# A change to a kernel

A Trainium2 kernel in raw Bass. Each change is traced through the code before it is run; then its result is given, and at the end why.

## The inputs

From the reference program:

~~~python
D_MODEL = 1024
BATCH = 1
SEQ = 2048
DEPTH = 1
DEC_BATCH = 1
DEC_SEQ = 64
PAST_LEN = 1024
CHUNK = 64
D_MIX = D_MODEL
D_CONV = D_MIX // 2
CONV_GROUPS = 8
CONV_W = 3
D_GLA = D_MIX - D_CONV
N_HEADS = 4
HEAD_V = D_GLA // N_HEADS
HEAD_K = HEAD_V // 2
D_QK = N_HEADS * HEAD_K
GATE_RANK = 16
GATE_TAU = 16.0
D_FF = 2816
FFN_CONV_W = 3
EPS = 1e-6
D_IN_PROJ = 3 * D_CONV + 2 * D_QK + D_GLA + GATE_RANK + D_GLA
SPLITS = list(np.cumsum([D_CONV, D_CONV, D_CONV, D_QK, D_QK, D_GLA, GATE_RANK])[:].tolist())
kernel_name = "hybrid_conv_gla_streaming_encoder_step"
_drawn_inputs = setup_inputs
def setup_inputs(seed: int = 0) -> dict:
    key = jax.random.key(seed)
    ks = jax.random.split(key, 20)
    f32 = jnp.float32
    nrm = lambda k, s, sc: jax.random.normal(k, s, f32) * sc
    return {
        "x_prompt": nrm(ks[0], (BATCH, SEQ, D_MODEL), 1.0),
        "x_sample": nrm(ks[1], (DEC_BATCH, DEC_SEQ, D_MODEL), 1.0),
        "state_conv": nrm(ks[2], (DEPTH, DEC_BATCH, CONV_W - 1, D_CONV), 1.0),
        "state_gla": nrm(ks[3], (DEPTH, DEC_BATCH, N_HEADS, HEAD_K, HEAD_V), 1.0),
        "state_ffn_conv": nrm(ks[4], (DEPTH, DEC_BATCH, FFN_CONV_W - 1, 2 * D_FF), 1.0),
        "w_in": nrm(ks[5], (DEPTH, D_MODEL, D_IN_PROJ), D_MODEL ** -0.5),
        "w_alpha": nrm(ks[6], (DEPTH, GATE_RANK, D_QK), GATE_RANK ** -0.5),
        "b_alpha": nrm(ks[7], (DEPTH, D_QK), 0.01),
        "conv_w": nrm(ks[8], (DEPTH, CONV_W, D_CONV), CONV_W ** -0.5),
        "g_conv": 1.0 + nrm(ks[9], (DEPTH, D_CONV), 0.02),
        "g_gla": 1.0 + nrm(ks[10], (DEPTH, HEAD_V), 0.02),
        "w_out": nrm(ks[11], (DEPTH, D_MIX, D_MODEL), D_MIX ** -0.5),
        "norm1": 1.0 + nrm(ks[12], (DEPTH, D_MODEL), 0.02),
        "norm2": 1.0 + nrm(ks[13], (DEPTH, D_MODEL), 0.02),
        "w_up": nrm(ks[14], (DEPTH, D_MODEL, 2 * D_FF), D_MODEL ** -0.5),
        "ffn_conv_w": nrm(ks[15], (DEPTH, FFN_CONV_W, 2 * D_FF), FFN_CONV_W ** -0.5),
        "w_down": nrm(ks[16], (DEPTH, D_FF, D_MODEL), D_FF ** -0.5),
        "final_norm": 1.0 + nrm(ks[17], (D_MODEL,), 0.02),
    }
def setup_inputs(seed=0):
    import zlib
    import numpy as np
    out = dict(_drawn_inputs(seed))
    spreads = {}
    factors = {'b_alpha': 8.0, 'g_conv': 4.526, 'g_gla': 6.947, 'norm2': 2.73, 'final_norm': 2.863}
    for name, (base, spread) in spreads.items():
        noise = np.random.default_rng([zlib.crc32(name.encode()), seed]).standard_normal(out[name].shape)
        drawn = base * np.exp(spread * noise) if base else spread * noise
        out[name] = __import__('jax').numpy.asarray(drawn.astype(out[name].dtype))
    for name, factor in factors.items():
        out[name] = (out[name] * factor).astype(out[name].dtype)
    return out
~~~

## The kernel

This version passes the check below. Parts that the changes do not touch are left out, as marked.

~~~python
from contextlib import ExitStack
import concourse.bass as bass
from concourse import mybir
F32 = mybir.dt.float32
F32R = mybir.dt.float32r
U32 = mybir.dt.uint32
ACT = mybir.ActivationFunctionType
ALU = mybir.AluOpType
P = 128
D = 1024
KT = D // P
SEQ = 2048
# ... lines 13 to 21 left out
NF = D_FF // P
# ... lines 23 to 30 left out
NB = 3
# ... lines 32 to 34 left out
TILES = [6, 6, 5]
# ... lines 36 to 54 left out
NP = 7
S1, S2, S3, S4 = 0, 1, 2, 3
A_RAW = {0: 0, 2: 1, 5: 3}
A_SUM = {1: S2, 3: S3, 4: S1, 6: S4}
# ... lines 59 to 67 left out
    return (T0[b] + t * P, False) if t < BTS[b] // P else (0, True)
def chunk_of(b, col):
    return next(c for c, (c0, n) in enumerate(CHUNKS[b]) if col < c0 + n)
def chunk_of_end(b, t):
    return chunk_of(b, sum(tile_cols(b, t)) - 1)
def last_tile_of(b, chunk):
    c0, n = chunk
    return max(t for t in range(TILES[b]) if tile_cols(b, t)[0] < c0 + n)
def unit_index(b, stage, slot, i):
    return b * BEFORE["end"][slot] + BEFORE[stage][slot] + i
def is_last(f):
    return isinstance(f, int) and f == NF - 1
def shares(counts, start):
    out, n = [], start
    for c in counts:
        out.append(range(n, n + c))
# ... lines 84 to 91 stand in the diff
    if isinstance(value, int) and value <= 0:
        return
    eng.wait_ge(sem, value)
def build(nc, x_prompt, x_sample, state_conv, state_gla, state_ffn, w_in, w_alpha, b_alpha, conv_w,
          g_conv, g_gla, w_out, norm1, norm2, w_up, ffn_conv_w, w_down, final_norm,
          y_prompt, y_sample, conv_prompt, gla_prompt, ffn_prompt, conv_sample, gla_sample, ffn_sample):
    with ExitStack() as ctx:
        def sem(name):
            return ctx.enter_context(nc.semaphore(name))
        def place(name, at, shape, dt=F32):
            size = 4
            for n in shape[1:]:
                size *= n
            return nc.alloc_sbuf_tensor_at(name, shape, dt, offset=at), -(-(at + size) // 32) * 32
        at = -(-nc.sbuf_base // 32) * 32
# ... lines 107 to 122 left out
        wq_hi, r1_at = place("wq_hi", w_at, [P, NP, 512], F32R)
        wq_lo, r2_at = place("wq_lo", w_mid, [P, NP, 512], F32R)
# ... lines 125 to 136 left out
        xo, x_end = place("xo", x_at, [P, NP, 2, 4 * CMAX], F32R)
        xo_raw, _ = place("xo_raw", x_at, [P, NP, 2, 4 * CMAX])
# ... lines 139 to 172 left out
        up_u, at = place("up_u", a_at, [P, 2, 2 + WMAX])
        up_y, at = place("up_y", at, [P, 2, WMAX])
        y_n, at = place("y_n", at, [P, 2, D])
        wd_raw, at = place("wd_raw", at, [P, D])
        wd_hi, at = place("wd_hi", at, [P, 2, D], F32R)
        wd_lo, at = place("wd_lo", at, [P, 2, D], F32R)
        hid_hi, at = place("hid_hi", at, [P, 2, WMAX], F32R)
        hid_lo, at = place("hid_lo", at, [P, 2, WMAX], F32R)
        tails_out, _ = place("tails_out", a_at, [2 * NF, 8, P])
        assert at <= a_end
        wu_raw, at = place("wu_raw", a_end, [P, 4, 512])
        wu_sum, at = place("wu_sum", at, [P, 4, 512])
        gain_2, _ = place("gain_2", at - 4 * D, [P, D])
        squares, _ = place("squares", at - 8 * D, [P, D])
        squares_2, _ = place("squares_2", x_at, [P, D])
# ... lines 188 to 193 stand in the diff
        lo_ready = [sem(f"lo_ready{s}") for s in range(SLOTS)]
        rows_zero, rows_ready, consts_ready, small_ready = sem("rows_zero"), sem("rows_ready"), sem("consts_ready"), sem("small_ready")
        rows_turned, params_ready = sem("rows_turned"), sem("params_ready")
        gain_ready, gain_2_ready = sem("gain_ready"), sem("gain_2_ready")
        gr_loaded, gr_high, gr_ready = sem("gr_loaded"), sem("gr_high"), sem("gr_ready")
        stored = [sem("stored0"), sem("stored1")]
        states_stored = sem("states_stored")
        tails_turned, tails_ready = sem("tails_turned"), sem("tails_ready")
        mid_stored, ops_stored, sums_stored = sem("mid_stored"), sem("ops_stored"), sem("sums_stored")
        gap_zero, x_sums = sem("gap_zero"), sem("x_sums")
        class Counts:
            def __init__(self, sems, base):
                self.sems, self.base = sems, base
            def wait(self, eng, name, value):
                if self.base[name] + value > 0:
                    eng.wait_ge(self.sems[name], self.base[name] + value)
            def inc(self, instruction, name):
                return instruction.then_inc(self.sems[name], 1)
        norm_sems = {name: sem(f"norm_{name}") for name in
# ... lines 213 to 224 left out
        def mix_counts(b):
            nt, nch, full = TILES[b], len(CHUNKS[b]), BTS[b] // P
            ng = len(z_groups(b))
            return {
# ... lines 229 to 235 left out
                "out_done": 8 * nt, "out_read": 8 * nt, "gap": CJ if b == NB - 1 else 0,
# ... lines 237 to 239 left out
        NZ = len(Z_COLS)
        GATE = NZ
        def z_groups(b):
            nch = len(Z_CHUNKS[b])
            return ([(n, c) for c in range(nch) for n in range(HEADS)] + [(GATE, c) for c in range(nch)]
                    + [(n, c) for n in range(HEADS, NZ) for c in range(nch)])
        mix_sems = {name: sem(f"mix_{name}") for name in mix_counts(0)}
        first = [norm_counts(b, 0) for b in range(NB)]
        second = [norm_counts(b, 1) for b in range(NB)]
        final = [norm_counts(b, 2) for b in range(NB)]
        mixes = [Counts(mix_sems, {name: sum(mix_counts(blk)[name] for blk in range(b)) for name in mix_sems})
                 for b in range(NB)]
        up_done = sem("up_done")
        r1_read, c11_read = sem("r1_read"), sem("c11_read")
        r2_read, r3_read, c22_read, c21_read, c12_read = (sem(f"{n}_read") for n in ("r2", "r3", "c22", "c21", "c12"))
# ... lines 255 to 268 stand in the diff
            r, smp = tile_row(b, t)
            return (x_sample if smp else x_prompt)[0, r:r + tile_cols(b, t)[1], :]
        def y_rows(b, t):
            r, smp = tile_row(b, t)
            return (y_sample if smp else y_prompt)[0, r:r + tile_cols(b, t)[1], :]
        def mid_rows(b, t):
            r, smp = tile_row(b, t)
            r += SEQ if smp else 0
            return x_mid[r:r + tile_cols(b, t)[1], :]
        def in_unit(c0):
            return w_in_v[:, :, c0:c0 + P]
        def early_tiles(b):
            return last_tile_of(b, Z_CHUNKS[b][0]) + 1
        def z_unit(b, n):
            return in_unit(Z_COLS[n]), n % SLOTS, unit_index(b, "z", n % SLOTS, n // SLOTS)
# ... lines 284 to 346 left out
        def before(b, f, n):
            if not isinstance(f, int) or f >= n:
# ... lines 349 to 356 left out
        def wu_source(i):
            tile, n = (wu_raw, A_RAW[i]) if i in A_RAW else (wu_sum, A_SUM[i])
            return tile[:, n, :]
        def up_load(b, f):
            return [w_up_v[:, :, bass.ds(m * D_FF + f * P, P)] for m in range(2)]
# ... lines 362 to 366 left out
        @block.sync
        def _(sp):
            def load_gain(src):
                sp.dma_start(gain[:, :], src.partition_broadcast(P)).then_inc(gain_ready, 16)
            def load_parameters():
                sp.wait_ge(rows_zero, 1)
                with nc.allow_non_contiguous_dma(reason="small parameters"):
                    for i in range(3):
                        sp.dma_start(rows[:, FFN_TAP + i, :], ffn_conv_w[0, i].rearrange("(f p) -> f p", p=P)).then_inc(rows_ready, 16)
                        sp.dma_start(rows[0:CJ, CONV_TAP + i, :], conv_w[0, i].rearrange("(f p) -> f p", p=P)).then_inc(rows_ready, 16)
                    for i in range(2):
                        sp.dma_start(rows[:, FFN_PREV + i, :], state_ffn[0, 0, i].rearrange("(f p) -> f p", p=P)).then_inc(rows_ready, 16)
                        sp.dma_start(rows[0:CJ, CONV_PREV + i, :], state_conv[0, 0, i].rearrange("(f p) -> f p", p=P)).then_inc(rows_ready, 16)
                    sp.dma_start(rows[0:CJ, G_CONV, :], g_conv[0].rearrange("(f p) -> f p", p=P)).then_inc(rows_ready, 16)
                    sp.dma_start(rows[0:1, G_GLA, :], g_gla).then_inc(rows_ready, 16)
# ... lines 382 to 387 stand in the diff
                             x_ops[b, i, :, :, 0:c]).then_inc(xo_loaded[i], 16)
            def load_resid(b, t):
                m = tile_cols(b, t)[1]
                sp.dma_start(resid[0:m, t, :], mid_rows(b, t)).then_inc(resid_ready[t // 4], 16)
            def store_result(b, t):
                final[b].wait(sp, "scaled", t + 1)
                m = tile_cols(b, t)[1]
                sp.dma_start(y_rows(b, t), y_n[0:m, t % 2, :]).then_inc(stored[t % 2], 16)
            for b in range(NB):
                mix, n1, n2 = mixes[b], first[b], second[b]
                prep = units(b)
                nt, c = TILES[b], HALF[b]
                def load_x(t, blk):
                    m = tile_cols(blk, t)[1]
                    sp.dma_start(x_in[0:m, t % NX, :], x_rows(blk, t)).then_inc(norm_sems[f"loaded{t % NX}"], 16)
# ... lines 403 to 456 left out
                else:
# ... lines 458 to 460 left out
                    mix.wait(sp, "out_done", 4 * nt)
# ... lines 462 to 472 left out
                if b == NB - 1:
                    mix.wait(sp, "out_done", 8 * nt)
                    n2.wait(sp, "squared", nt)
                    for i in range(3, 5):
                        load_x_op(0, i)
                n2.wait(sp, "hi", 2 * nt)
                for i, k, c0 in ((0, 0, 0), (2, 4, 0), (6, 4, c)):
                    sp.dma_start(x_ops[b, i, :, :, 0:c], xs[:, k:k + 4, c0:c0 + c]).then_inc(ops_stored, 16)
                sp.wait_ge(x_sums, sums_before(b + 1))
                for i, n in X_SUM.items():
                    sp.dma_start(x_ops[b, i, :, :, 0:c], tst[:, n, :, 0:c]).then_inc(sums_stored, 16)
            sp.wait_ge(ops_stored, 16 * 3 * NB)
            for i in range(5, NP):
                load_x_op(0, i)
            sp.wait_ge(sums_stored, 16 * 4 * NB)
            sp.wait_ge(states_stored, 16 * 2)
# ... lines 489 to 494 stand in the diff
                g = b * NF + f
                if isinstance(f, int) and f == 0 and b == 0:
                    for t in range(TILES[0]):
# ... lines 498 to 516 stand in the diff
                ffn_step(b, 1)
                ffn_loop(sp, lambda f, d: ffn_step(b, f))
                ffn_step(b, NF - 2, more=not last)
                ffn_step(b, NF - 1, more=not last)
            b = NB - 1
            for t in range(TILES[b]):
                if t == TILES[b] - 1:
                    sp.wait_ge(tails_ready, 2)
                    for i, dst in enumerate((ffn_prompt, ffn_sample)):
                        for r in range(2):
                            sp.dma_start(dst[0, 0, r].rearrange("(f p) -> f p", p=P), tails_out[:, 2 * i + r, :]).then_inc(states_stored, 16)
                    for i, dst in enumerate((conv_prompt, conv_sample)):
                        for r in range(2):
                            sp.dma_start(dst[0, 0, r].rearrange("(f p) -> f p", p=P), tails_out[0:CJ, 4 + 2 * i + r, :]).then_inc(states_stored, 16)
                store_result(b, t)
            sp.wait_ge(states_stored, 16 * 10)
# ... lines 533 to 535 left out
        def _(pool):
# ... lines 537 to 550 left out
            for b in range(NB):
                mix, n1, n2 = mixes[b], first[b], second[b]
                prep = units(b)
                nt, nch, ncol = TILES[b], len(CHUNKS[b]), NCOL[b]
                if b == NB - 1:
                    mixes[b - 1].wait(pool, "out_done", 8 * TILES[b - 1])
# ... lines 557 to 599 left out
            def low_up(g, i):
                pool.wait_ge(wu_hi, NP * g + i + 1)
# ... lines 602 to 604 left out
                last.then_inc(wu_lo, 1)
            def low_x(b, i):
                c = HALF[b]
                pool.wait_ge(xo_high, NP * b + i + 1)
                v = [t[:, XO_AT[i], n, :].rearrange("p (k c) -> p k c", k=4)[:, :, 0:c] for t, n in ((xo, 1), (xo_raw, 1), (xo, 0))]
                for k in range(4):
                    last = pool.tensor_tensor(v[0][:, k], v[1][:, k], v[2][:, k].bitcast(F32), ALU.subtract)
                last.then_inc(xo_low_p, 1)
# ... lines 613 to 619 left out
                for r in (slice(0, n // 2), slice(n // 2, n)):
                    last = pool.tensor_tensor(hid_lo[:, par, r], up_y[:, 0, r], hid_hi[:, par, r].bitcast(F32), ALU.subtract)
                last.then_inc(h_lo, 1)
            def low_down(g, par):
                pool.wait_ge(wd_high, g + 1)
                for r in (slice(0, 512), slice(512, 1024)):
                    last = pool.tensor_tensor(wd_lo[:, par, r], wd_raw[:, r], wd_hi[:, par, r].bitcast(F32), ALU.subtract)
                last.then_inc(wd_low, 1)
            mixes[NB - 1].wait(pool, "cy", CJ)
            pool.memset(up_u[:, :, 0:GAP], 0.0).then_inc(halo, 1)
            mixes[NB - 1].wait(pool, "out_done", 6 * TILES[NB - 1])
            low_up(0, 0)
            low_up(0, 1)
            low_x(0, 2)
            low_up(0, 2)
# ... lines 635 to 646 stand in the diff
                    low_hidden(*prev, 1 - par)
                if first_f:
                    low_x(b, 4)
                for i in range(NP - 1):
                    if more:
# ... lines 652 to 659 stand in the diff
                last = b == NB - 1
                ffn_step(b, 0, 0)
                ffn_step(b, 1, 1)
                ffn_loop(pool, lambda f, d: ffn_step(b, f, d))
                ffn_step(b, NF - 2, 0)
                ffn_step(b, NF - 1, 1, more=not last)
            low_hidden(NB - 1, NF - 1, 1)
        @block.scalar
        def _(act):
            def norm_rstd(norm, i, m, src, junk):
                s = slice(i % 2, i % 2 + 1)
                norm.inc(act.activation(junk, src, ACT.Square, accum_out=ssq[0:m, s]), "squared")
                norm.wait(act, "squared", i + 1)
                norm.inc(act.activation(msq[0:m, s], ssq[0:m, s], ACT.Ln, scale=1 / D, bias=eps_t[0:m, :]), "mean")
                norm.wait(act, "mean", i + 1)
                norm.inc(act.activation(rstd[0:m, s], msq[0:m, s], ACT.Exp, scale=-0.5), "rstd")
            def norm_copy(norm, i, b, t, dst):
                c0, m = tile_cols(b, t)
                for h in range(2):
                    norm.wait(act, "turned", 2 * i + h + 1)
                    norm.inc(act.activation(dst[:, 4 * h:4 * h + 4, c0:c0 + m],
                                            ps[:, 4 + 2 * (i % 2) + h, :].rearrange("p (k c) -> p k c", k=4)[:, :, 0:m],
# ... lines 682 to 687 stand in the diff
                c = HALF[b]
                act.wait_ge(xo_loaded[i], 16 * (b + 1))
                v = [t[:, XO_AT[i], n, :].rearrange("p (k c) -> p k c", k=4)[:, :, 0:c] for t, n in ((xo, 0), (xo_raw, 1))]
                act.activation(v[0], v[1], ACT.Copy).then_inc(xo_high, 1)
            def keep_rows(b, f):
                for m in range(2):
                    col = m * NF + f
                    n = BTS[b]
                    act.activation(at_column(ffn_half[:, b] if b < NB - 1 else ffn_tail, col), up_u[:, m, n:n + 2], ACT.Copy)
                    if b == NB - 1:
                        act.activation(at_column(ffn_tail_s, col), up_u[:, m, n + GAP + DEC:n + GAP + DEC + 2], ACT.Copy)
            def earlier_rows(b, m, f):
                col = m * NF + f
                if b:
                    act.activation(up_u[:, m, 0:2], at_column(ffn_half[:, b - 1], col), ACT.Copy)
# ... lines 703 to 705 left out
            def taps_start(b, m, f):
# ... lines 707 to 709 left out
                return act.activation(up_y[:, m, 0:w], up_u[:, m, 2:2 + w], ACT.Copy,
                                      scale=params[:, FFN_TAP + 2, bass.ds(m * NF + f, 1)])
            def finish_up(b, f):
# ... lines 713 to 715 left out
                act.activation(up_y[:, 1, 0:w], up_y[:, 1, 0:w], ACT.Silu).then_inc(silu, 1)
# ... lines 717 to 730 left out
            def final_rstd(b, t):
                m = tile_cols(b, t)[1]
                act.wait_ge(bank_free, 4 + down_before(b, NF - 1) + 2 * (t + 1))
                final[b].wait(act, "scaled", t - 1)
                wait(act, stored[t % 2], 16 * stores_before(b, t))
                norm_rstd(final[b], t, m, resid[0:m, t, :], y_n[0:m, t % 2, :])
            act.wait_ge(consts_ready, 9)
            for b in range(NB):
                mix, n1, n2 = mixes[b], first[b], second[b]
# ... lines 740 to 767 left out
                for t in range(nt):
# ... lines 769 to 774 left out
                    for u in prep.get(("norm1", t), []):
                        high_unit(act, u, (mixes[b - 1], "out_done", 8 * TILES[b - 1]) if b else None)
# ... lines 777 to 787 left out
                act.preload_act_table(ACT.Silu)
                mix.wait(act, "z_read", n_r)
                for n in range(HEADS):
                    act.activation(gla_y[:, n, 0:ncol], gla_y[:, n, 0:ncol], ACT.Silu)
# ... lines 792 to 854 left out
                for ev in mix_events(b):
# ... lines 856 to 867 left out
                    more = t + 1 < nt
                    if ev[0] == "X":
                        if more:
# ... lines 871 to 875 left out
                    if ev[0] == ("Y" if tile_cols(b, t)[1] == P else "X") and more:
                        gate_exps(t + 1)
                        k_end_exp(t + 1)
                    if ev[0] == "Z":
                        o_rs(t)
                        if more:
# ... lines 882 to 901 left out
                for p in range(3):
                    for u in prep["out", p]:
                        high_unit(act, u, (mix, "out_done", 2 * nt * (p + 1)))
                order = LAST_ORDER[b]
                junk = squares
                if b == NB - 1:
                    high_x(0, 0)
                    junk = squares_2
                for j in range(nt + 2):
# ... lines 911 to 913 left out
                        mix.wait(act, "out_read", 6 * nt + 2 * (j + 1))
                        norm_rstd(n2, j, m, resid[0:m, order[j], :], junk[0:m, :])
                    if j >= 2:
                        norm_copy(n2, j - 2, b, order[j - 2], xs)
                    if b == NB - 1:
                        if j == 1:
                            act.wait_ge(wu_loaded, 32)
                            high_up(0, 0)
                        if j == 2:
                            high_x(0, 1)
                        if j == 3:
                            act.wait_ge(wu_summed, S2 + 1)
                            high_up(0, 1)
                        if j == 4:
                            high_x(0, 2)
# ... lines 929 to 942 stand in the diff
                edge = f if isinstance(f, int) else None
                prev = before(b, f, 1)
                if prev:
                    finish_up(*prev)
# ... lines 947 to 979 stand in the diff
                act.wait_ge(wd_loaded, 16 * (g + 1))
# ... lines 981 to 988 stand in the diff
                wait(act, taps_g, 2 * g)
                earlier_rows(b, 1, f)
                act.wait_ge(c21_read, g + 1)
                wait(act, gated, g)
                taps_start(b, 1, f).then_inc(y_g, 1)
                if more:
                    act.wait_ge(up_done, NP * g + 6)
                    high_up(g + 1, 5)
# ... lines 997 to 1005 stand in the diff
                last = b == NB - 1
                ffn_step(b, 0, 0)
                ffn_step(b, 1, 1)
                ffn_loop(act, lambda f, d: ffn_step(b, f, d))
                ffn_step(b, NF - 2, 0)
                ffn_step(b, NF - 1, 1, more=not last)
            b = NB - 1
            finish_up(b, NF - 1)
            high_hidden(b, NF - 1, 1)
            act.preload_act_table_set("natural_log_exp_and_others")
            for t in range(TILES[b]):
                final_rstd(b, t)
        @block.tensor
        def _(pe):
            def product(out, pairs, first=True, final=True, skip=False):
# ... lines 1021 to 1038 left out
            for b in range(NB):
                mix, n1, n2 = mixes[b], first[b], second[b]
# ... lines 1041 to 1061 left out
                if b:
                    mixes[b - 1].wait(pe, "out_read", 8 * TILES[b - 1])
# ... lines 1064 to 1162 left out
                for ev in mix_events(b):
# ... lines 1164 to 1175 left out
                    more = t + 1 < nt
                    if ev[0] == "X":
                        outputs_1(t)
                        if more:
                            gate_product(t + 1)
                    if ev[0] == "Y":
                        outputs_2(t)
                        if more:
                            gate_sums(t + 1)
                    if ev[0] == "Z":
                        mean_squares(t)
                        if more:
# ... lines 1188 to 1191 left out
                for p in range(4):
# ... lines 1193 to 1198 left out
                    for j, t in enumerate(LAST_ORDER[b] if p == 3 else range(nt)):
# ... lines 1200 to 1202 left out
                        for h in range(2):
                            if n >= 4:
                                mix.wait(pe, "out_read", n - 3)
                            mix.inc(product(ps[0:m, n % 4, :], [
                                (xt_hi[:, k, c0:c0 + m], xt_lo[:, k, c0:c0 + m],
                                 w_hi[:, s, h * 512:(h + 1) * 512], w_lo[:, s, h * 512:(h + 1) * 512])
                                for k, s in zip(ks, ss)]), "out_done")
# ... lines 1210 to 1242 left out
            def down_ready(b, f):
                g = b * NF + f
                pe.wait_ge(h_lo, g + 1)
                pe.wait_ge(wd_low, g + 1)
            def ffn_step(b, f, par):
                g = b * NF + f
                edge = f if isinstance(f, int) else None
# ... lines 1250 to 1253 left out
                for i in range(NP):
                    pe.wait_ge(wu_lo, NP * g + i + 1)
                    if edge == 0:
                        if i in LOW_BY_V:
                            pe.wait_ge(xo_low_v, len(LOW_BY_V) * b + LOW_BY_V.index(i) + 1)
                        else:
                            pe.wait_ge(xo_low_p, len(LOW_BY_P) * b + LOW_BY_P.index(i) + 1)
# ... lines 1261 to 1275 left out
                    if edge == 0 and b == 0 and i < 2:
                        turn_2(TILES[NB - 1] - 2 + i)
                    if prev2:
                        down(*prev2, par, tails[i])
                    if prev and heads[i]:
                        if not ready:
                            down_ready(*prev)
                        ready = True
                        down(*prev, 1 - par, heads[i])
            mixes[NB - 1].wait(pe, "out_read", 8 * TILES[NB - 1])
            for b in range(NB):
                ffn_step(b, 0, 0)
                if b == 0:
                    second[NB - 1].wait(pe, "hi", 2 * TILES[NB - 1])
                ffn_step(b, 1, 1)
                ffn_loop(pe, lambda f, d: ffn_step(b, f, d))
# ... lines 1292 to 1297 stand in the diff
            down(b, NF - 1, 1, range(0, 4))
            pe.wait_ge(y_a, NB * NF)
            for i in range(8):
                src = (ffn_tail, ffn_tail_s, conv_tail, conv_tail_s)[i // 2]
                w = 2 * NF if i < 4 else CJ
                last = pe.transpose(ps[0:w, i // 4, (i % 4) * P:(i % 4 + 1) * P], src[:, i % 2, :], ident[:, :])
                if i % 4 == 3:
                    last.then_inc(tails_turned, 1)
            down(b, NF - 1, 1, range(4, 2 * TILES[b]))
        @block.vector
        def _(dve):
            def norm_scale(norm, i, m, src, scale, dst):
                norm.wait(dve, "rstd", i + 1)
                norm.inc(dve.scalar_tensor_tensor(dst[0:m, i % 2, :], src, rstd[0:m, i % 2:i % 2 + 1], scale[0:m, :],
                                                  ALU.mult, ALU.mult), "scaled")
            def norm_low(norm, b, t):
                c0, m = tile_cols(b, t)
                for h in range(2):
                    norm.wait(dve, "hi", 2 * t + h + 1)
                    k = slice(4 * h, 4 * h + 4)
                    norm.inc(dve.tensor_tensor(xt_lo[:, k, c0:c0 + m],
                                               ps[:, 4 + 2 * (t % 2) + h, :].rearrange("p (k c) -> p k c", k=4)[:, :, 0:m],
                                               xt_hi[:, k, c0:c0 + m].bitcast(F32), ALU.subtract), "lo")
            def low_x(b, i):
                c = HALF[b]
                dve.wait_ge(xo_high, NP * b + i + 1)
                v = [t[:, XO_AT[i], n, :].rearrange("p (k c) -> p k c", k=4)[:, :, 0:c] for t, n in ((xo, 1), (xo_raw, 1), (xo, 0))]
                dve.tensor_tensor(v[0], v[1], v[2].bitcast(F32), ALU.subtract).then_inc(xo_low_v, 1)
            def sum_up(g, part):
                a0, a1, g0, g1 = (wu_raw[:, n, :] for n in range(4))
                s1, s2, s3, s4 = (wu_sum[:, n, :] for n in range(4))
# ... lines 1329 to 1334 stand in the diff
                else:
                    dve.tensor_tensor(s3, a0, g0, ALU.subtract).then_inc(wu_summed, 1)
                    dve.wait_ge(wu_summed, 4 * g + 2)
                    dve.tensor_tensor(s4, a1, s2, ALU.subtract).then_inc(wu_summed, 1)
            for b in range(NB):
                mix, n1, n2 = mixes[b], first[b], second[b]
                nt, nch, ncol = TILES[b], len(CHUNKS[b]), NCOL[b]
                if b == 0:
                    dve.wait_ge(gain_ready, 16)
                for t in range(nt):
                    m = tile_cols(b, t)[1]
                    n1.wait(dve, "turned", 2 * (t - 1))
                    norm_scale(n1, t, m, x_in[0:m, t % NX, :], gain, x_n)
                    if t:
                        norm_low(n1, b, t - 1)
# ... lines 1350 to 1413 left out
                for ev in mix_events(b):
# ... lines 1415 to 1451 left out
                    more = t + 1 < nt
                    if ev[0] == "X":
                        next_state(t, 0)
                        if more:
                            pre_gate(t + 1)
                            log_gate(t + 1)
                    if ev[0] == "Y":
                        next_state(t, 1)
                        if more:
                            decays(t + 1)
                    if ev[0] == "Z":
                        if more:
# ... lines 1464 to 1472 left out
                def add_out(p, t):
                    m = tile_cols(b, t)[1]
                    for h in range(2):
                        s = slice(h * 512, (h + 1) * 512)
                        mix.wait(dve, "out_done", n_out + h + 1)
# ... lines 1478 to 1514 left out
                if b == NB - 1:
                    low_x(0, 0)
                for j in range(nt + 3):
# ... lines 1518 to 1521 left out
                    if b == NB - 1 and j == 4:
                        low_x(0, 1)
# ... lines 1524 to 1544 left out
            def add_taps(b, m, f, start, sums):
# ... lines 1546 to 1548 left out
                if isinstance(f, int) and g == 0:
                    dve.wait_ge(halo, 1)
                dve.wait_ge(start, g + 1)
                for tap in (1, 0):
                    dve.scalar_tensor_tensor(y, up_u[:, m, tap:tap + w], params[:, FFN_TAP + tap, bass.ds(m * NF + f, 1)], y,
# ... lines 1554 to 1557 left out
                w = tap_cols(b)
                add_taps(b, 0, f, y_a, taps_a)
                dve.wait_ge(silu, g + 1)
                dve.tensor_tensor(up_y[:, 0, 0:w], up_y[:, 0, 0:w], up_y[:, 1, 0:w], ALU.mult).then_inc(gated, 1)
            def final_scale(b, t):
                m = tile_cols(b, t)[1]
                norm_scale(final[b], t, m, resid[0:m, t, :], gain, y_n)
            def put(b, m, bank, part, done):
                h = HALF[b]
                if b < NB - 1:
                    last = dve.tensor_tensor(up_u[:, m, 2 + h:2 + 2 * h], ps[:, bank, 0:h], part[:, 0:h], ALU.add)
                else:
                    n, s = BTS[b] - h, BTS[b] - h + GAP
                    dve.tensor_tensor(up_u[:, m, 2 + h:2 + h + n], ps[:, bank, 0:n], part[:, 0:n], ALU.add)
                    last = dve.tensor_tensor(up_u[:, m, 2 + h + s:2 + h + s + DEC], ps[:, bank, s:s + DEC], part[:, s:s + DEC], ALU.add)
                last.then_inc(done, 1)
# ... lines 1574 to 1580 stand in the diff
                edge = f if isinstance(f, int) else None
                prev, prev2 = before(b, f, 1), before(b, f, 2)
                tails = tail_shares(*prev2) if prev2 else None
                heads = head_shares(*prev) if prev else None
                at_last = edge == NF - 1 and b + 1 < NB
                def adds(i):
                    if prev2:
                        add_down(*prev2, par, tails[i])
                    if prev:
                        add_down(*prev, 1 - par, heads[i])
                if prev:
                    finish_up(*prev)
                if edge == 0 and b:
                    low_x(b, 3)
                adds(0)
                dve.wait_ge(up_done, NP * g + 2)
                dve.wait_ge(r1_read, g + 1)
                dve.tensor_tensor(r_2[:, 0:h], ps[:, 1, 0:h], r_1[:, 0:h], ALU.add).then_inc(r2_read, 1)
                if edge == 1 and b:
# ... lines 1600 to 1613 stand in the diff
                put(b, 1, 2, r_3, c22_read)
# ... lines 1615 to 1620 stand in the diff
                dve.tensor_tensor(up_u[:, 1, 2:2 + h], ps[:, 1, 0:h], r_1[:, 0:h], ALU.add).then_inc(c21_read, 1)
                adds(5)
# ... lines 1623 to 1631 stand in the diff
                adds(6)
                if edge == 0 and b:
                    for t in range(2):
                        final_scale(b - 1, t)
            for b in range(NB):
                last = b == NB - 1
                ffn_step(b, 0, 0)
                ffn_step(b, 1, 1)
                dve.wait_ge(resid_ready[1], 16 * sum(nt - 4 for nt in TILES[:b + 1]))
                ffn_loop(dve, lambda f, d: ffn_step(b, f, d))
                ffn_step(b, NF - 2, 0)
                ffn_step(b, NF - 1, 1, more=not last)
            b = NB - 1
            finish_up(b, NF - 1)
            for share in tail_shares(b, NF - 2):
                add_down(b, NF - 2, 0, share)
            for t in range(TILES[b] + 1):
# ... lines 1649 to 1654 left out
                if t:
                    final_scale(b, t - 1)
# ... lines 1657 to 1660 left out
def kernel(**inputs):
# ... lines 1662 to 1666 left out
    for name in _INS:
        a = _np.ascontiguousarray(inputs[name])
        arrays[f"in_{name}_dram"] = a
        args.append(nc.dram_tensor(f"in_{name}_dram", a.shape, mybir.dt.from_np(a.dtype), kind="ExternalInput").ap())
    for i, shape in enumerate(_OUTS):
        args.append(nc.dram_tensor(f"out_{i}_dram", shape, F32, kind="ExternalOutput").ap())
    build(nc, *args)
    r = _run(nc, [arrays], core_ids=[0])
    return tuple(r.results[0][f"out_{i}_dram"] for i in range(len(_OUTS)))
~~~

## The check

Each version is built for the chip and then run in the instruction-level simulator with its race detector on. The run must end, and the outputs must be finite and agree with the reference within bounds. A version can fail by a data race, a semaphore race, a deadlock, NaN or inf, wrong values, a read of memory that it has not written, or a refusal by the build. The simulator fills memory that was never written with NaN and refuses most reads of bytes that still belong to an earlier tile. The race detector takes semaphore waits and drains, with what follows from them, as order. Queue order serves between TensorE's matmuls and transposes, except in the row-tile case below; on another engine it does not order a compute instruction's write after an earlier compute instruction's read, whatever the distance. It also counts as data races, when nothing orders them, two engines on one PSUM bank and 32-partition quadrant, reads included; two matmuls from different row tiles of one tiling mode into one bank and quadrant; and two Pool instructions in which different Q7 cores both read or both write the same 16 partitions, the cores being counted from each operand's start partition. A wait on an engine's compute instruction covers its earlier compute instructions. Most reads of SBUF or PSUM bytes last written under another tensor's name are refused, padding included.

## Change 1, to the kernel above

~~~diff
--- before.py
+++ after.py
@@ -84,8 +84,12 @@
         n += c
     return out
 def head_shares(b, f):
+    if b == NB - 1 and isinstance(f, int) and f == NF - 2:
+        return shares([0] * NP, 0)
     return shares(LAST_HEAD_SHARE if is_last(f) else HEAD_SHARE[2 * TILES[b]], 0)
 def tail_shares(b, f):
+    if b == NB - 1 and isinstance(f, int) and f == NF - 2:
+        return shares([2 * TILES[b]], 0)
     counts = LAST_TAIL_SHARE if is_last(f) else TAIL_SHARE[2 * TILES[b]]
     return shares(counts, 2 * TILES[b] - sum(counts))
 def wait(eng, sem, value):
@@ -188,6 +192,7 @@
         assert at <= nc.sbuf_usable_end
         ps = ctx.enter_context(nc.psum_tensor("ps", [P, 8, 512], F32))
         x_mid = nc.dram_tensor("x_mid", [SEQ + DEC, D], F32).ap()
+        w_sums = nc.dram_tensor("w_sums", [NF, P, 4, 512], F32).ap()
         x_ops = nc.dram_tensor("x_ops", [NB, NP, P, 4, CMAX], F32).ap()
         raw_ready = [sem(f"raw_ready{s}") for s in range(SLOTS)]
         hi_ready = [sem(f"hi_ready{s}") for s in range(SLOTS)]
@@ -255,14 +260,15 @@
         halo, gap_rows, y_g, y_a, taps_g, taps_a = sem("halo"), sem("gap_rows"), sem("y_g"), sem("y_a"), sem("taps_g"), sem("taps_a")
         silu, gated, h_hi, h_lo = sem("silu"), sem("gated"), sem("h_hi"), sem("h_lo")
         wu_loaded, wu_summed, wu_hi, wu_lo = sem("wu_loaded"), sem("wu_summed"), sem("wu_hi"), sem("wu_lo")
+        wu_stored, wu_cached = sem("wu_stored"), sem("wu_cached")
         wd_loaded, wd_high, wd_low = sem("wd_loaded"), sem("wd_high"), sem("wd_low")
         down_done, bank_free, down_half = sem("down_done"), sem("bank_free"), sem("down_half")
         xo_loaded = [sem(f"xo_loaded{i}") for i in range(NP)]
         xo_high, xo_low_v, xo_low_p = sem("xo_high"), sem("xo_low_v"), sem("xo_low_p")
         resid_ready = [sem("resid_ready0"), sem("resid_ready1")]
         DOWN_BEFORE = [sum(2 * TILES[blk] * NF for blk in range(b)) for b in range(NB)]
-        LOW_BY_V = (0, 1, 3, 5)
-        LOW_BY_P = (2, 4, 6)
+        LOW_BY_V = (0, 1, 3, 5, 6)
+        LOW_BY_P = (2, 4)
         w_in_v = w_in[0].rearrange("(k p) c -> p k c", p=P)
         w_up_v = w_up[0].rearrange("(k p) c -> p k c", p=P)
         def x_rows(b, t):
@@ -382,6 +388,10 @@
             def load_up(b, f):
                 for m, src in enumerate(up_load(b, f)):
                     sp.dma_start(wu_raw[:, 2 * m:2 * m + 2, :].rearrange("p n (k c) -> p (n k) c", c=P), src).then_inc(wu_loaded, 16)
+            def store_sums(f):
+                sp.dma_start(w_sums[bass.ds(f, 1)].rearrange("o p n c -> p (o n) c"), wu_sum[:, :, :]).then_inc(wu_stored, 16)
+            def load_sums(f):
+                sp.dma_start(wu_sum[:, :, :], w_sums[bass.ds(f, 1)].rearrange("o p n c -> p (o n) c")).then_inc(wu_cached, 16)
             def load_x_op(b, i):
                 c = HALF[b]
                 sp.dma_start(xo_raw[:, XO_AT[i], 1, :].rearrange("p (k c) -> p k c", k=4)[:, :, 0:c],
@@ -489,6 +499,7 @@
             second[NB - 1].wait(sp, "turned", 2 * TILES[NB - 1])
             sp.wait_ge(mid_stored, 16 * sum(TILES))
             sp.wait_ge(wu_summed, 4)
+            store_sums(0)
             sp.wait_ge(wu_lo, 6)
             load_up(0, 1)
             def ffn_step(b, f, more=True):
@@ -498,19 +509,31 @@
                         load_resid(0, t)
                 wait(sp, wd_low, g)
                 sp.dma_start(wd_raw[:, :], w_down[0, bass.ds(f * P, P), :]).then_inc(wd_loaded, 16)
-                if isinstance(f, int) and f < 2 and b:
-                    for t in range(2) if f == 0 else range(2, TILES[b - 1]):
-                        store_result(b - 1, t)
-                        if t < TILES[b]:
-                            load_resid(b, t)
-                if isinstance(f, int) and f == NF - 1 and b + 1 < NB:
+                last_f = is_last(f)
+                if last_f and b + 1 < NB:
                     for i in range(NP):
                         sp.wait_ge(up_done, NP * g + i + 1)
                         load_x_op(b + 1, i)
+                if b < NB - 1 or not last_f:
+                    if b or last_f:
+                        sp.wait_ge(wu_lo, NP * (g + 1))
+                        sp.wait_ge(wu_stored, 16 * NF)
+                        load_sums(0 if last_f else f + 1)
+                    else:
+                        sp.wait_ge(wu_summed, 4 * (g + 2))
+                        store_sums(f + 1)
+                if isinstance(f, int) and f == 1 and b:
+                    results(b, range(2, TILES[b - 1]))
                 if more:
-                    sp.wait_ge(wu_summed, 4 * (g + 2))
                     sp.wait_ge(wu_lo, NP * (g + 1) + 6)
                     load_up(b, f + 2 if not isinstance(f, int) or f + 2 < NF else f + 2 - NF)
+                if isinstance(f, int) and f == 0 and b:
+                    results(b, range(2))
+            def results(b, tiles):
+                for t in tiles:
+                    store_result(b - 1, t)
+                    if t < TILES[b]:
+                        load_resid(b, t)
             for b in range(NB):
                 last = b == NB - 1
                 ffn_step(b, 0)
@@ -635,12 +658,10 @@
             low_up(0, 3)
             mixes[NB - 1].wait(pool, "out_done", 8 * TILES[NB - 1])
             low_up(0, 4)
-            low_x(0, 4)
             low_up(0, 5)
-            low_x(0, 6)
             def ffn_step(b, f, par, more=True):
                 g = b * NF + f
-                first_f = isinstance(f, int) and f == 0 and b > 0
+                first_f = isinstance(f, int) and f == 0
                 prev = before(b, f, 1)
                 low_up(g, NP - 1)
                 if prev:
@@ -652,8 +673,6 @@
                         low_up(g + 1, i)
                     if i == 4:
                         low_down(g, par)
-                        if first_f:
-                            low_x(b, 6)
                 if is_last(f) and b + 1 < NB:
                     low_x(b + 1, 2)
             for b in range(NB):
@@ -682,6 +701,11 @@
                                             ACT.Copy), "hi")
             def at_column(t, col):
                 return t[:, :, bass.ds(col, 1)].rearrange("p a b -> p (a b)")
+            def sums_ready(g, n, cached):
+                if cached:
+                    act.wait_ge(wu_cached, 16 * (g - NF + 1))
+                else:
+                    act.wait_ge(wu_summed, 4 * g + n + 1)
             def high_up(g, i):
                 act.activation(wq_hi[:, i, :], wu_source(i), ACT.Copy).then_inc(wu_hi, 1)
             def high_x(b, i):
@@ -929,14 +953,12 @@
                         if j == 5:
                             high_up(0, 2)
             act.preload_act_table(ACT.Silu)
-            for i in range(3, NP):
-                if i == 4:
-                    mixes[NB - 1].wait(act, "out_done", 8 * TILES[NB - 1])
-                if i < NP - 1:
-                    if i in A_SUM:
-                        act.wait_ge(wu_summed, A_SUM[i] + 1)
-                    high_up(0, i)
-                high_x(0, i)
+            act.wait_ge(wu_summed, S3 + 1)
+            high_up(0, 3)
+            high_x(0, 3)
+            mixes[NB - 1].wait(act, "out_done", 8 * TILES[NB - 1])
+            high_up(0, 4)
+            high_up(0, 5)
             def ffn_step(b, f, par, more=True):
                 g = b * NF + f
                 h = HALF[b]
@@ -947,33 +969,32 @@
                 act.wait_ge(up_done, NP * g + 1)
                 wait(act, c21_read, g)
                 act.activation(r_1[:, 0:h], ps[:, 3 * par, 0:h], ACT.Copy).then_inc(r1_read, 1)
-                act.wait_ge(wu_summed, 4 * g + 4)
+                sums_ready(g, S4, b > 0)
                 high_up(g, 6)
                 if prev:
                     high_hidden(*prev, 1 - par)
-                if edge == 0 and b:
+                if edge == 0:
                     high_x(b, 4)
                 if edge == 1 and b:
                     act.preload_act_table_set("natural_log_exp_and_others")
                     final_rstd(b - 1, 2)
                     final_rstd(b - 1, 3)
-                    act.preload_act_table(ACT.Silu)
                 if more:
                     act.wait_ge(wu_loaded, 32 * (g + 2))
                     high_up(g + 1, 0)
                     act.wait_ge(up_done, NP * g + 2)
-                    act.wait_ge(wu_summed, 4 * (g + 1) + S2 + 1)
+                    sums_ready(g + 1, S2, b > 0 or is_last(f))
                     high_up(g + 1, 1)
                 act.wait_ge(up_done, NP * g + 3)
                 wait(act, taps_a, 2 * g)
                 act.activation(up_u[:, 0, 2:2 + h], ps[:, 3 * par, 0:h], ACT.Copy).then_inc(c11_read, 1)
                 earlier_rows(b, 0, f)
-                if edge == 0 and b:
+                if edge == 0:
                     high_x(b, 5)
                 if more:
                     high_up(g + 1, 2)
                     act.wait_ge(up_done, NP * g + 4)
-                    act.wait_ge(wu_summed, 4 * (g + 1) + S3 + 1)
+                    sums_ready(g + 1, S3, b > 0 or is_last(f))
                     high_up(g + 1, 3)
                     act.wait_ge(up_done, NP * g + 5)
                     high_up(g + 1, 4)
@@ -981,8 +1002,12 @@
                 if prev:
                     wait(act, down_done, down_before(*prev))
                 act.activation(wd_hi[:, par, :], wd_raw[:, :], ACT.Copy).then_inc(wd_high, 1)
-                if edge == 0 and b:
+                if edge == 0:
                     high_x(b, 6)
+                if edge == 1 and b:
+                    for t in range(4, TILES[b - 1]):
+                        final_rstd(b - 1, t)
+                    act.preload_act_table(ACT.Silu)
                 if edge == NF - 1 and b + 1 < NB:
                     high_x(b + 1, 0)
                     high_x(b + 1, 1)
@@ -997,9 +1022,9 @@
                 if edge == NF - 1 and b + 1 < NB:
                     high_x(b + 1, 2)
                     high_x(b + 1, 3)
-                if edge in (0, 1) and b:
+                if edge == 0 and b:
                     act.preload_act_table_set("natural_log_exp_and_others")
-                    for t in range(2) if edge == 0 else range(4, TILES[b - 1]):
+                    for t in range(2):
                         final_rstd(b - 1, t)
                     act.preload_act_table(ACT.Silu)
             for b in range(NB):
@@ -1292,6 +1317,7 @@
                 ffn_step(b, NF - 2, 0)
                 ffn_step(b, NF - 1, 1)
             b = NB - 1
+            down_ready(b, NF - 2)
             for share in tail_shares(b, NF - 2):
                 down(b, NF - 2, 0, share)
             down_ready(b, NF - 1)
@@ -1329,6 +1355,7 @@
                 if part == 0:
                     dve.wait_ge(wu_loaded, 32 * (g + 1))
                     wait(dve, wu_lo, NP * g)
+                    wait(dve, wu_stored, 16 * g)
                     dve.tensor_tensor(s1, g0, g1, ALU.add).then_inc(wu_summed, 1)
                     dve.wait_ge(wu_summed, 4 * g + 1)
                     dve.tensor_tensor(s2, s1, a0, ALU.subtract).then_inc(wu_summed, 1)
@@ -1574,7 +1601,6 @@
             dve.memset(msq[:, 0:1], 0.0).then_inc(bank_free, 4)
             sum_up(0, 1)
             low_x(0, 3)
-            low_x(0, 5)
             def ffn_step(b, f, par, more=True):
                 g = b * NF + f
                 h = HALF[b]
@@ -1600,14 +1626,14 @@
                     final_scale(b - 1, 2)
                     final_scale(b - 1, 3)
                 adds(1)
-                if more:
+                if b == 0 and not is_last(f):
                     sum_up(g + 1, 0)
                     sum_up(g + 1, 1)
                 adds(2)
                 dve.wait_ge(up_done, NP * g + 4)
                 dve.tensor_tensor(r_3[:, 0:h], ps[:, 1, 0:h], r_1[:, 0:h], ALU.add).then_inc(r3_read, 1)
                 adds(3)
-                if edge == 0 and b:
+                if edge == 0:
                     low_x(b, 5)
                 dve.wait_ge(up_done, NP * g + 5)
                 dve.wait_ge(r3_read, g + 1)
@@ -1615,6 +1641,11 @@
                 if edge == 1:
                     dve.wait_ge(resid_ready[0], 16 * 4 * (b + 1))
                 adds(4)
+                if edge == 0:
+                    low_x(b, 6)
+                if edge == 1 and b:
+                    for t in range(4, TILES[b - 1]):
+                        final_scale(b - 1, t)
                 if at_last:
                     low_x(b + 1, 0)
                 dve.wait_ge(up_done, NP * g + 6)
@@ -1623,9 +1654,6 @@
                 if at_last:
                     low_x(b + 1, 1)
                 add_taps(b, 1, f, y_g, taps_g)
-                if edge == 1 and b:
-                    for t in range(4, TILES[b - 1]):
-                        final_scale(b - 1, t)
                 dve.wait_ge(up_done, NP * g + 7)
                 dve.wait_ge(r2_read, g + 1)
                 put(b, 0, 2, r_2, c12_read)
~~~

### Trace

1. Hunks in order.
 - `head_shares`/`tail_shares`: for b=2, f=20, no head share and one tail share of all 10.
 - New DRAM `w_sums`; semaphores `wu_stored`, `wu_cached`.
 - `LOW_BY_V` gains 6, `LOW_BY_P` loses it.
 - SP: `store_sums`, `load_sums`; the order of results, sums and `load_up` changes.
 - Pool: no early `low_x(0,4)`, no `low_x(...,6)`.
 - ACT: `sums_ready`; `high_x(0,4..6)` move into step 0; tiles 4 and 5 of the final norm move earlier in step 1.
 - PE: one `down_ready(b, NF - 2)`.
 - DVE: `wait(dve, wu_stored, 16 * g)`; sums only in block 0; `low_x` 5 and 6 in step 0; `final_scale` of tiles 4 and 5 after `adds(4)`.

2. Counts of sums, with NF=22. DVE makes sums for g=0 before the steps and for g+1 at g=0..20, so `wu_summed` ends at 88. SP stores f=0 after `wu_summed` 4. At g=0 it waits 8 and stores 1; at g=20 it waits 88 and stores 21. That is 22 stores, 352, equal to `16 * NF`. No wait asks for more: `sums_ready(g, S4, b > 0)` at g=21 wants 88, and every uncached use has g≤21.

3. Is `wu_sum` overwritten while a store reads it? `sum_up(g,0)` waits `wu_stored` 16g, which covers stores 0..g-1, and store g is issued only after sum g. One store is in flight at a time, so the full 16 is unambiguous. The earlier ACT and Pool readers are covered by `wait(dve, wu_lo, NP * g)`.

4. Cached loads. At g=21 SP waits `wu_lo` 154 and `wu_stored` 352, then loads f=0; ACT asks for 16*(22-22+1)=16. At g=22 load f=1 brings 32, asked at g+1=23. At g=43 load f=0 is the 23rd, asked as 16*(44-22+1)=368. At g=64 the load of 21 is outside `if more`, giving 16*44=704, asked by 65-22+1=44. At g=65 none is issued. `wu_lo` 7(g+1) includes `low_up(g,6)`, which follows ACT's `high_up(g,6)` through `wu_hi`, so the load cannot overwrite a live source. The Trainium skill's DMA page says that only the full count shows landed data, and these waits ask for full counts with one load in flight.

5. `wu_raw`: the old `wu_summed 4*(g+2)` wait before `load_up` protected DVE's reads. In block 0 with f≤20 the `else` branch still has it. From g=21 on, DVE makes no sum from the raw data being replaced; raw entries 0, 2 and 5 are covered by `wu_lo` 7(g+1)+6.

6. Does step 21 of block 0 deadlock? SP now reaches `load_sums(0)` only after `up_done` NP*g+7, while ACT waits for it before copying c11. What do products 2..6 need? Product 2 reuses bank 3*par after `r1_read`, made earlier by ACT. Products 3 and 5 use bank 1, released by DVE's `r2_read` and `r3_read`. Products 4 and 6 use bank 2; the second needs `c22_read`, whose `put` comes before DVE's `low_x(b+1,0)`. None of these values is c11. Heads of g-1 need `h_lo`, and ACT's `high_hidden` is before `sums_ready`. Adds 0..4 need no new ACT work, and the adds of index 5 are only needed beyond four banks. The PE wait lines 1250-1253 and 1261-1275 are left out; from the printed readers the chain runs PE, DVE, PE, SP, ACT with no return.

7. Step 0 of block 0. `xo_high` increments stay in the order 0..6. DVE lows run 0,1,3 before, then 5,6: `xo_low_v` 4 and 5, matching indices 3 and 4 of `LOW_BY_V`. For b=1: 0 and 1 at the last step, 3 at entry, then 5 and 6, giving 10. Pool gives 2 then 4, two a block; the printed `low_x(b + 1, 2)` stays, and `first_f` now covers block 0.

8. Do those lows block each other? ACT does `high_x(0,4)` after product 0, which frees Pool, then product 4. `high_x(5)` follows product 2's copy; DVE's `low_x(b,5)` waits only on that. `low_x(b,6)` is after c22; `high_x(6)` needs `up_done` 5, `wd_loaded`, and the downs of two steps back. Those come from PE before product 6, unless a tail share sits at index 6, where the old Pool low would have blocked product 6 as well. No new cycle.

9. SP in steps 0 and 1 of b≥1. Step 0: `wd_raw`, `load_sums(1)`, `load_up`, then results 0 and 1, which need scaling at DVE's step end; that asks nothing of step 1. Step 1: `wd_raw`, `load_sums(2)`, results 2..5, then `load_up`. The loads that ACT needs in step 1 are all issued before the blocking results. `resid_ready[0]` needs tiles 2 and 3 stored, scaled by DVE before `adds(1)`.

10. Tiles 4 and 5: `final_rstd(b-1,5)` needs all 12 adds of the last f, while DVE does `final_scale` before `adds(5)`. Could `LAST_TAIL_SHARE` hold something at index 5? That table is left out. The wait for `resid_ready[0]` directly before `adds(4)` shows that new-block heads may begin at index 4, and down indices run in order through `bank_free`, so old tails should finish by then. This is an inference, not a printed count. `stored` for slots 0 and 1 comes from tiles 2 and 3, which SP reaches.

11. The activation table stays at the log/exp set between `final_rstd(3)` and the later preload of Silu. Besides `final_rstd` of tiles 4 and 5, the work between is `Copy`; the Trainium skill's ScalarE page says copy appears in every set. Silu of `finish_up` belongs to the next step's start, after the reload.

12. Tail of block 2: in step 21, prev is (2,20) with seven empty heads, prev2 is (2,19), unchanged. PE's tail then calls `down_ready(b, NF-2)` and does ranges 0..9; DVE walks the same `tail_shares`. `hid_hi` slot 0 is not overwritten by `high_hidden(b, NF-1, 1)`. ACT's `down_before(*prev)` asks only for downs through f=19.

13. Legality: `w_sums[bass.ds(f,1)]` is [1,128,4,512], rearranged to [128,4,512], equal to `wu_sum`, with dim 0 as partitions. Each row of `w_sums` is written before it is loaded, and `wu_sum` keeps its name. DVE's `low_x(6)` has the same form as 0, 1, 3 and 5.

14. Weighing: no fault follows from printed lines. The riskiest access is the DMA overwrite of `wu_sum`, closed by `sp.wait_ge(wu_lo, NP * (g + 1))` with `wu_stored`. The residual risk is a deadlock in step 1 through the unseen share table. A pass is the forecast.

Verdict before the run: it passes the check (chance of passing: 77 in 100).

### Result

The version passed the check. It also gave the right result on a Trainium2 chip.

## Why change 1 passed

A near version deadlocked:

~~~text
DeadlockException: Deadlock detected!
simulate(): machine quiescent with 20 timeline(s) still parked — deadlock:
  core 0 I-13072: parked on SemWait { wait: SyncWait { sync_type: semaphore, id: 208, ant_name: Some("wu_lo"), wait_mode: sem_ge_imm, wait_value: Some(457), wait_reg: None }, receive_overhead_ns: 12 }
  core 0 I-16111: parked on SemWait { wait: SyncWait { sync_type: semaphore, id: 197, ant_name: Some("y_g"), wait_mode: sem_ge_imm, wait_value: Some(65), wait_reg: None }, receive_overhead_ns: 7 }
[cut]
~~~

From that version to this one:

~~~diff
--- before.py
+++ after.py
@@ -515,5 +515,5 @@
                         sp.wait_ge(up_done, NP * g + i + 1)
                         load_x_op(b + 1, i)
-                if more:
+                if b < NB - 1 or not last_f:
                     if b or last_f:
                         sp.wait_ge(wu_lo, NP * (g + 1))
~~~

The weak place is the second-to-last step of the last block. SP runs `ffn_step(b, NF - 2, more=not last)`, so `more` is False at b=2, f=20, g=64. ACT runs the same step with `more` True and asks `sums_ready(g + 1, S2, b > 0 or is_last(f))`, that is `wu_cached` 16*(65-22+1) = 704. The condition `if b < NB - 1 or not last_f:` still issues `load_sums(21)` there, the 44th load counted from g=21, which gives 704.

The near version had `if more:` in that place. At g=64 it skips the load, 43 loads leave 688, and ACT stops for ever before `high_up(65, 1)`. The message fits: `wu_lo` 457 is 7*65+1+1, PE's wait for product 1 of g=65, which needs that `high_up` through Pool. `y_g` 65 is DVE's `dve.wait_ge(start, g + 1)` at g=64, whose increment follows the blocked wait in ACT's code. ACT's own parked wait lies in the cut part, so it is likely, not shown.

The deciding rule is in the code: a wait needs as many increments as its value counts. The chip run confirms this version only; the near version on a chip is not run.

The trace in hindsight. The forecast was right. Step 4 decided it: "At g=64 the load of 21 is outside `if more`, giving 16*44=704" is exactly the load that the near version lacked. The recount agrees: 43 loads for g=21..63, 688, and one more at g=64. The other counts also hold: 22 stores give 352, `wu_summed` ends at 88, and `xo_low_v` reaches 10 after b=1. Steps 6 and 10 rested on left-out lines: the PE waits in step 6, the table `LAST_TAIL_SHARE` in step 10. The pass settles both doubts for this version, the hand-over from block 0 to block 1 and the earlier `final_rstd` of tiles 4 and 5. Step 14 named the overwrite of `wu_sum` as riskiest, while the near failure came from the missing load that step 4 had checked.

To carry over. When a load is moved under a flag that each engine's last steps pass differently, count the issued loads against the largest value its consumer waits for, at the last two steps of the last block in particular.
